# A change to a kernel

A Trainium2 kernel in raw Bass. Each change is traced through the code before it is run; then its result is given, and at the end why.

## The inputs

From the reference program:

~~~python
D_MODEL = 1024
BATCH = 1
SEQ = 512
DEPTH = 1
N_META = 16
D_MIX = D_MODEL
GLA_HEADS = 4
GLA_DK = D_MIX // 4 // GLA_HEADS
GLA_DV = D_MIX // 2 // GLA_HEADS
GLA_RANK = 16
GLA_TAU = 16.0
GLA_CHUNK = 64
GLA_PAD = GLA_CHUNK - N_META
SWA_HEADS = 8
SWA_KV_HEADS = 2
SWA_GROUP = SWA_HEADS // SWA_KV_HEADS
SWA_HD = D_MIX // 2 // SWA_HEADS
SWA_WINDOW = 128
SWA_BLOCK = 128
ROPE_DIM = SWA_HD // 4
ROPE_THETA = 500000.0
D_FF = 4 * D_MODEL
EPS = 1e-5
IN_SIZES = (GLA_HEADS * GLA_DK,
            GLA_HEADS * GLA_DK,
            GLA_HEADS * GLA_DV,
            GLA_HEADS * GLA_DV,
            GLA_RANK,
            SWA_HEADS * SWA_HD,
            SWA_KV_HEADS * SWA_HD,
            SWA_KV_HEADS * SWA_HD)
D_IN = sum(IN_SIZES)
MIX_WIDTH = D_MODEL
M_HEADS = 4
M_HEAD_DIM = (MIX_WIDTH // 2) // M_HEADS
M_WIDTH = M_HEADS * M_HEAD_DIM
CONV_WIDTH = 4
CHUNK = 64
D_HEADS = 4
D_HEAD_DIM = (MIX_WIDTH // 2) // (2 * D_HEADS)
D_WIDTH = D_HEADS * 2 * D_HEAD_DIM
def setup_inputs(seed=0):
    out = dict(first_inputs(seed))
    for name, value in second_inputs(seed + 1).items():
        if name != "x":
            out[name + "_2"] = value
    return out
def setup_inputs(seed=0):
    import zlib
    import numpy as np
    out = dict(_drawn_inputs(seed))
    spreads = {}
    factors = {'norm_mix_w': 3.104,
     'b_gate': 2.841,
     'gla_norm_w': 6.266,
     'sinks': 64.0,
     'norm_ff_w': 3.295,
     'final_norm_w': 2.853,
     'ada_b_2': 3.47,
     'norm1_g_2': 8.0,
     'conv_b_2': 48.141,
     'mlstm_norm_g_2': 8.0,
     'lambda_q1_2': 3.534,
     'lambda_k1_2': 3.298,
     'lambda_q2_2': 4.383,
     'lambda_k2_2': 3.769,
     'diff_norm_g_2': 8.0,
     'norm2_g_2': 8.0,
     'peer_w_query_2': 3.416,
     'peer_sub_keys_2': 3.419,
     'peer_u_2': 3.818,
     'peer_v_2': 3.409,
     'final_g_2': 8.394}
    for name, (base, spread) in spreads.items():
        noise = np.random.default_rng([zlib.crc32(name.encode()), seed]).standard_normal(out[name].shape)
        drawn = base * np.exp(spread * noise) if base else spread * noise
        out[name] = __import__('jax').numpy.asarray(drawn.astype(out[name].dtype))
    for name, factor in factors.items():
        out[name] = (out[name] * factor).astype(out[name].dtype)
    return out
~~~

## The kernel

This version passes the check below. Parts that the changes do not touch are left out, as marked.

~~~python
from contextlib import ExitStack
import numpy as np
import concourse.bass as bass
from concourse import mybir
F32 = mybir.dt.float32
U32 = mybir.dt.uint32
R32 = mybir.dt.float32r
BF16 = mybir.dt.bfloat16
ALU = mybir.AluOpType
ACT = mybir.ActivationFunctionType
AX = mybir.AxisListType.X
NT = 4
# ... lines 13 to 17 left out
COLS = [("ident", 128), ("mhalf", 4), ("mixw", 8), ("ffw", 8), ("n1g", 8), ("bgate", 2), ("adab", 48), ("ccol", 8),
        ("convw", 32), ("convb", 8), ("gbi", 1), ("gbf", 1), ("wgu", 256), ("cos", TA), ("sin", TA),
        ("rot", 128), ("masks", 8 * 128), ("wmask", 272), ("negm", 128), ("caus", 128), ("reset", TA),
        ("iota", 128), ("pidx", 1), ("sel", 512)]
COFF = {}
# ... lines 23 to 39 left out
NP_RING = 2
CW = 256
NU = 3
# ... lines 43 to 56 stand in the diff
class Marks(dict):
    counted = False
    def __missing__(self, key):
# ... lines 60 to 65 left out
class Lane:
    def __init__(self, e, own, sems, at):
        self.e, self.own, self.sems, self.at = e, own, sems, at
        self.n, self.passed, self.last = {}, {}, (None, 0)
    def mark(self, name=None, *key, by=1):
        name = name or self.own
        self.n[name] = self.n.get(name, 0) + by
        self.last = (self.sems[name], self.n[name])
        if name != self.own:
            self.at[(name, *key)] = self.last
        return self.sems[name], by
    def wait_ge(self, sem, value):
        if sem is not None and self.passed.get(sem.name, 0) < value:
            self.passed[sem.name] = value
            self.e.wait_ge(sem, value)
# ... lines 81 to 83 left out
STEPS = (
    "mm", "turn", "meta_t", "gl_mm", "gl_tr", "gl_st", "gl_o", "gl_ot", "sw_s", "sw_t", "sw_o", "adam", "ml_c",
    "ml_m", "ml_k", "ml_o", "df_s", "df_t", "df_o", "ot", "tk_s", "id_t", "w_t", "vm", "ada", "lo", "ms", "rows", "q",
    "qb", "lo_x", "meta_v", "ev_v", "gl_q", "gl_cp", "gl_dl", "gl_kh",
    "gl_S", "gl_og", "gl_ms", "gl_on", "sw_b", "sw_m", "sw_p", "mx_lo", "res", "adas", "ff_s", "ff_lo", "cv_0",
    "cv_y", "mg", "ml_b", "lam", "hn_s", "ml_d", "ml_w", "ml_h", "df_m", "df_p", "df_h", "o_lo", "tk_e", "tk_g",
# ... lines 90 to 93 left out
    "gw_t", "gw_c", "wn",
)
def build(nc, packs, rows, brows, x, meta, W, skT, ucols, utab, vtab, out):
    ctx = ExitStack()
    with ctx:
# ... lines 99 to 104 left out
        raw = sb("raw", NP_RING * 8 * CW)
        hres = sb("hres", 4096)
        cols = sb("cols", NCOL)
        rowb = sb("rowb", NROW)
        mod = sb("mod", 16)
        sm = sb("small", 640)
# ... lines 111 to 143 left out
        A2b = cols[:, COFF["masks"][0]:COFF["masks"][0] + 1024]
# ... lines 145 to 182 left out
        Qd, Kd = (co(1024).rearrange("p (a c) -> p a c", a=2) for _ in range(2))
# ... lines 184 to 205 left out
        csil = sm[:, 96:104]
        acc = [col("reset", 0, 256), col("reset", 256, 512)]
        ones = col("rot")
        sc1 = sm[:, 104:112]
        sc_ff.close()
        sc_2 = scope()
        big2 = sbs(sc_2, "big2", BIG2)
        c2 = Carve(big2, 0, BIG2)
# ... lines 214 to 231 left out
        Pd = [co2(512) for _ in range(4)]
        aTt = [co2(512).rearrange("p (j c) -> p j c", j=4) for _ in range(2)]
        ho4, sqb = co2(2048).rearrange("p (t c) -> p t c", t=NT), co2(2048)
        ac, emc = sm[:, 128:144], sm[:, 144:160]
        dn = sm[:, 160:164]
        sel = cols[0:4, COFF["sel"][0]:COFF["sel"][0] + 512]
        dg8 = sm[:, 300:428]
        lt, ls = sm[:, 208:272], sm[:, 272:276]
        sc_m2.close()
        sc_c = scope()
# ... lines 242 to 247 stand in the diff
        c3 = Carve(big2, 12288, BIG2)
        skw = c3(2048)
# ... lines 250 to 261 stand in the diff
        wT = c3(256).rearrange("p (i k) -> p i k", i=2)
        gwT = c3(256).rearrange("p (i k) -> p i k", i=2)
        i1T = c3(256)
        i2b = c3(128).bitcast(BF16).rearrange("p (i k) -> p i k", i=2)
        actT0 = c3(256)
        gw = dead("sel", 512).rearrange("p (t k) -> p t k", t=NT)
        eid = dead("wgu", 256).bitcast(U32).rearrange("p (i k) -> p i k", i=2)
        eidf = dead("rot", 128)
# ... lines 270 to 278 stand in the diff
        actT1 = sb("actT1", 256)
        Adt = Aj[:, :].rearrange("p (t j) -> p j t", j=JC)
        Atd = Aj[:, :].rearrange("p (t j) -> p t j", j=JC)
        un = [raw[:, i * 1024:(i + 1) * 1024].rearrange("p (k c) -> p k c", k=8) for i in range(NU)]
        hb = hres[:, 0:1024]
        qslot = lambda t: [big2[:, 4096 + t * 2048 + i * 1024:5120 + t * 2048 + i * 1024] for i in range(2)]
# ... lines 285 to 292 stand in the diff
        NG = len(gs)
        slot_at, times, follows = [], [], []
        free, count = [], [0] * NG
# ... lines 296 to 303 left out
        sems = {n: ctx.enter_context(nc.semaphore(n))
                for n in (*OWN, *LANDED, *STEPS, *(f"l_g{i}" for i in range(NG)))}
        at = Marks()
# ... lines 307 to 316 left out
        def raw_of(n):
            name, i = order[n]
            return raw[:, (n % NP_RING) * 2048:(n % NP_RING) * 2048 + W[name][i].shape[1]]
# ... lines 320 to 323 left out
        def beside(*gens):
            gens = list(gens)
            while gens:
                for g in list(gens):
                    if next(g, "end") == "end":
# ... lines 329 to 333 left out
        def both(*gens):
            gens = list(gens)
            while gens:
                for g in list(gens):
                    if next(g, "end") == "end":
# ... lines 339 to 341 left out
        def ada_upto(name, i):
            u = unit[name, i] + 1
            return sum(o[0] == "ada" for o in order[:next(n for n, o in enumerate(order) if unit.get(o) == u)])
        def gathered(st, t, k):
            n = STAGES.index((st, t)) * NB + k
            return slot_at[n], (sems[f"l_g{slot_at[n]}"], 16 * times[n])
        def gather_before(st, t, k):
            n = follows[STAGES.index((st, t)) * NB + k]
# ... lines 350 to 352 left out
            return ("dot", pt, n % NB) if ps == "U" else ("vm", pt, n % NB)
        def pace(st, t, i):
            for what, a, z, first, last in BESIDE[st, t]:
# ... lines 356 to 364 stand in the diff
            return sems[f"l_pan{n % NP_RING}"], 16 * (n // NP_RING + 1)
        def both_of(f, g):
            def h(t):
# ... lines 368 to 370 left out
        def tensor_program(e):
# ... lines 372 to 465 left out
            def rope(i):
                xap, _, _, key = ropes[i]
# ... lines 468 to 725 left out
            for k in range(8):
                o3, b, h4 = (hoM if k < 4 else hoD), k % 4, k % 4
                if k > 3:
                    P.wait_ge(*at["o_lo", k - 4])
                for t in range(NT):
                    ins = e.transpose(PS[b][:, t * 128:(t + 1) * 128], o3[:, t, h4 * 128:(h4 + 1) * 128], ident)
# ... lines 732 to 756 left out
                P.wait_ge(*at[held[b]])
            def turn(what, t, src, free):
                P.wait_ge(*at[held[4]])
# ... lines 760 to 766 stand in the diff
                    turn("gw_t", t, gw[:, t, :], ("gw_c", t))
            def dense(j):
                pair, c = j // 2, 256 * (j % 2)
# ... lines 770 to 787 left out
                                   rhs=Atd[:, 4 * g + q, :], start=True, stop=True)
                ins.then_inc(*P.mark("ex", r, g))
            def ext(s):
# ... lines 791 to 797 stand in the diff
                        c = (4 * g + q) % 128
                        ins = e.matmul(PS[6][:, q * 128:(q + 1) * 128], lhsT=identb[:, c:c + 1].to_broadcast([128, 128]),
                                       rhs=i2b[:, i, :], start=True, stop=True)
# ... lines 801 to 803 left out
            def beside_gathers(st, t, i):
                for what, a, z in pace(st, t, i):
                    if what == "topk":
                        a, z = scored(a), scored(z)
                    for n in range(a, z):
                        if what == "topk":
                            keys(*ranked(n))
                        elif what == "ids":
                            ids(RANKED[n])
                        elif what == "dense":
# ... lines 814 to 820 stand in the diff
                        beside_gathers(st, t, k)
                    P.wait_ge(*at["wgt", t])
                    turn("w_t", t, w_[:, t, :], ("w_c", t))
                    continue
                for m in range(32):
                    P.wait_ge(*at["wn", t, m // 2])
# ... lines 827 to 838 left out
        def vector_program(e):
# ... lines 840 to 876 left out
            def mean(st, eps):
                def f(t):
                    V.wait_ge(*at["ssq", st, t])
                    e.tensor_scalar(sm[:, t:t + 1], sm[:, t:t + 1], 1.0 / 1024.0, eps, ALU.mult, ALU.add
                                    ).then_inc(*V.mark("ms", st, t))
                return f
            def scaled(st, rows3):
                def f(t):
                    V.wait_ge(*at["rstd", st, t])
                    e.tensor_scalar(rows3[:, t, :], h3[:, t, :], sm[:, 8 + t:9 + t], None, ALU.mult
                                    ).then_inc(*V.mark("rows", st, t))
                return f
            def turned(st, scale, bias, q2):
                def f(t):
                    for g in range(2):
                        p = PS[6 + g][:, :].rearrange("p (k c) -> p k c", k=4)
                        q = q2[:, g * 512:(g + 1) * 512].rearrange("p (k c) -> p k c", k=4)
                        s_ = scale[:, 4 * g:4 * g + 4].rearrange("p (k o) -> p k o", o=1).to_broadcast([128, 4, 128])
# ... lines 895 to 899 left out
                        if bias is not None:
                            b_ = bias[:, 4 * g:4 * g + 4].rearrange("p (k o) -> p k o", o=1).to_broadcast([128, 4, 128])
# ... lines 902 to 920 left out
            e.tensor_scalar(sm[0:NM, 4:5], sm[0:NM, 4:5], 1.0 / 1024.0, 1e-5, ALU.mult, ALU.add).then_inc(*V.mark("meta_v", "m"))
            V.wait_ge(*at["meta_r", 2])
            e.tensor_scalar(mrow, mrow, sm[0:NM, 12:13], None, ALU.mult).then_inc(*V.mark("meta_v", "s"))
            mw = col("mixw").rearrange("p (k o) -> p k o", o=1).to_broadcast([128, 8, NM])
# ... lines 925 to 990 left out
            def gla():
# ... lines 992 to 1053 left out
                for c in range(NT):
# ... lines 1055 to 1063 left out
                    e.tensor_reduce(s4, sq.rearrange("p (h v) -> p h v", h=4), AX, ALU.add).then_inc(*V.mark())
# ... lines 1065 to 1073 left out
            def swa(g):
# ... lines 1075 to 1077 left out
                for n in range(NT):
# ... lines 1079 to 1089 left out
                    e.tensor_reduce(mx, Sa[:, :, w0:272], AX, ALU.max).then_inc(*V.mark())
# ... lines 1091 to 1261 left out
            def head_norm(i, o3, dst, gate, eps, s4, r4):
# ... lines 1263 to 1265 left out
                e.tensor_reduce(s4, sqb.rearrange("p (n c) -> p n c", c=128), AX, ALU.add).then_inc(*V.mark())
# ... lines 1267 to 1271 left out
                ov = o3.rearrange("p t (h c) -> p (t h) c", h=4)
                V.wait_ge(*at["hn_r", i, 3])
                e.tensor_tensor(ov, ov, r4.rearrange("p (n o) -> p n o", o=1).to_broadcast([128, 16, 128]), ALU.mult
# ... lines 1275 to 1277 left out
            def mlstm():
                for h in range(4):
# ... lines 1280 to 1296 left out
                    for pr in range(2):
# ... lines 1298 to 1311 left out
                        e.tensor_tensor(hoM[:, 2 * pr:2 * pr + 2, h * 128:(h + 1) * 128], p2[:, :, 0:128],
                                        d2.rearrange("p (t o) -> p t o", o=1).to_broadcast([128, 2, 128]), ALU.mult
                                        ).then_inc(*V.mark("ml_h", h, pr))
                        yield
                yield from head_norm("m", hoM, hoM, mo.rearrange("p t (h c) -> p (t h) c", h=4), 1e-6, sm[:, 176:192],
                                     sm[:, 192:208])
            def diff(i2):
                so = sm[:, 276 + 12 * i2:288 + 12 * i2]
                P0, P1 = Pd[2 * i2], Pd[2 * i2 + 1]
                b0, b1 = 3 + 2 * i2, 4 + 2 * i2
                for t in range(NT):
                    n = (t + 1) * 128
                    for h in (i2, i2 + 2):
# ... lines 1325 to 1328 left out
                        for p, b in ((0, b0), (1, b1)):
                            e.tensor_reduce(so[:, p:p + 1], PS[b][:, 0:n], AX, ALU.max).then_inc(*V.mark())
# ... lines 1331 to 1348 left out
            beside(head_norm("d", ho4, hoD, dg8.rearrange("p (o c) -> p o c", o=1).to_broadcast([128, 16, 128]), 1e-6,
                             sm[:, 428:444], sm[:, 444:460]))
# ... lines 1351 to 1357 left out
            def modulated(t):
                V.wait_ge(*at["rstd", "N", t])
                e.scalar_tensor_tensor(out=h2[:, t, :], in0=h3[:, t, :], scalar=sm[:, 8 + t:9 + t], in1=A2b, op0=ALU.mult,
# ... lines 1361 to 1365 left out
            def top16(vals, src, idx, done=None):
                e.max(vals[:, 0:8], src).then_inc(*V.mark())
                V.wait_ge(*V.last)
                e.max_index(idx[:, 0:8], vals[:, 0:8], src).then_inc(*V.mark())
                V.wait_ge(*V.last)
                e.match_replace(src, vals[:, 0:8], src, -3.0e38).then_inc(*V.mark())
                V.wait_ge(*V.last)
# ... lines 1373 to 1425 stand in the diff
                e.tensor_copy(sm[:, 128:136], fv[:, :, 0]).then_inc(*V.mark())
                V.wait_ge(*V.last)
                e.tensor_tensor(gv_, fv, sm[:, 128:136].rearrange("p (h o) -> p h o", o=1).to_broadcast([128, 8, 16]), ALU.subtract
                                ).then_inc(*V.mark("tk_g", t, 0))
                V.wait_ge(*at["tk_x", t])
                e.tensor_reduce(sm[:, 136:144], gv_, AX, ALU.add).then_inc(*V.mark())
                V.wait_ge(*V.last)
                e.reciprocal(sm[:, 136:144], sm[:, 136:144]).then_inc(*V.mark())
                V.wait_ge(*V.last)
                e.tensor_tensor(gv_, gv_, sm[:, 136:144].rearrange("p (h o) -> p h o", o=1).to_broadcast([128, 8, 16]), ALU.mult
                                ).then_inc(*V.mark("tk_g", t, 1))
# ... lines 1437 to 1440 left out
            first_head(7)
            def take_ids(t):
                V.wait_ge(*at["id_t", t])
# ... lines 1444 to 1452 stand in the diff
                    return
                pr = g // 2 - 1
                iot = iotaf[:, r * JC:(r + 1) * JC].rearrange("p (o j) -> p o j", o=1).to_broadcast([128, 8, JC])
                own = i1T[:, 8 * pr:8 * pr + 8].rearrange("p (c o) -> p c o", o=1).to_broadcast([128, 8, JC])
                V.wait_ge(*V.last)
                e.tensor_tensor(jm.rearrange("p (c j) -> p c j", j=JC), iot, own, ALU.is_equal).then_inc(*V.mark())
                V.wait_ge(*V.last)
                V.wait_ge(*at["ex", r, 2 * pr + 1])
                e.tensor_tensor(jm, jm, PS[(5, 7)[pr % 2]][:, :], ALU.mult).then_inc(*V.mark("ex_p", (r, pr)))
                V.wait_ge(*V.last)
                e.tensor_reduce((actT0, actT1)[r][:, 8 * pr:8 * pr + 8], jm.rearrange("p (c j) -> p c j", j=JC), AX, ALU.add
                                ).then_inc(*V.mark())
                if r and pr % 16 == 15:
                    i = pr // 16
                    c = slice(128 * i, 128 * (i + 1))
# ... lines 1468 to 1471 left out
                    V.wait_ge(*at["wn", i, 15])
                    e.tensor_tensor(wT[:, i, :], actT0[:, c], gwT[:, i, :], ALU.mult).then_inc(*V.mark("w_c", 2 + i))
            def finish(t):
                V.wait_ge(*at["vm", t, 127])
                V.wait_ge(*V.last)
                for hf in range(2):
                    ins = e.tensor_tensor(jk2[:, hf * 512:(hf + 1) * 512], PS[hf][:, :], g2b[:, hf * 512:(hf + 1) * 512], ALU.mult)
# ... lines 1479 to 1482 left out
                e.tensor_tensor(hb, hb, jk2, ALU.add).then_inc(*V.mark())
                V.wait_ge(*V.last)
                e.tensor_tensor_reduce(out=jk2, in0=hb, in1=hb, scale=1.0, scalar=0.0, op0=ALU.mult, op1=ALU.add,
                                       accum_out=sm[:, 0:1]).then_inc(*V.mark())
                V.wait_ge(*V.last)
                e.tensor_scalar(sm[:, 0:1], sm[:, 0:1], 1.0 / 1024.0, 1e-6, ALU.mult, ALU.add).then_inc(*V.mark("fin_m", t))
            def finish_out(t):
# ... lines 1490 to 1496 stand in the diff
                        if what == "topk":
                            next(rankings)
                        elif what == "ids":
# ... lines 1500 to 1506 stand in the diff
                        if t and k == 0:
                            finish(0)
                        if t and k == 40:
                            finish_out(0)
                        i, landed = gathered(st, t, k)
                        V.wait_ge(*landed)
# ... lines 1513 to 1518 stand in the diff
                    e.tensor_tensor(w_[:, t, :], w_[:, t, :], gw[:, t, :], ALU.mult).then_inc(*V.mark("wgt", t))
                    V.wait_ge(*at["w_t", t])
# ... lines 1521 to 1530 left out
        def scalar_program(e):
# ... lines 1532 to 1537 left out
            def rounded(u):
                o = next(o for o in unit if unit[o] == u)
                n = slot_of[o]
                hi, _ = halves_of(o)
# ... lines 1542 to 1545 left out
                e.activation(hi, raw_of(n), ACT.Copy).then_inc(*A.mark("hi", u))
# ... lines 1547 to 1549 left out
            def sums(st, junk, after):
                def f(t):
                    A.wait_ge(*after(t))
                    A.wait_ge(*A.last)
                    e.activation(junk, h3[:, t, :], ACT.Square, accum_out=sm[:, t:t + 1]).then_inc(*A.mark("ssq", st, t))
                return f
            def halves(st, s, q2, after):
                def f(t):
                    for g in range(2):
                        p = (PS[6 + g][:, :] if q2 is None else q2[:, g * 512:(g + 1) * 512]).rearrange("p (k c) -> p k c", k=4)
                        A.wait_ge(*at[after, st, t, g])
                        if st == "N" and t >= 2:
                            e.activation(h2T[g][:, :, (t - 2) * 128:(t - 1) * 128], p, ACT.Copy).then_inc(*A.mark())
                        e.activation(s.xh3[:, 4 * g:4 * g + 4, t * 128:(t + 1) * 128], p, ACT.Copy).then_inc(*A.mark("hi_x", st, t, g))
# ... lines 1564 to 1567 left out
            e.activation(sa.xh[:, 8 * TA:NX], zpad, ACT.Copy).then_inc(*A.mark())
            e.activation(sa.xl[:, 8 * TA:NX], zpad, ACT.Copy).then_inc(*A.mark())
            stA = [sums("A", junkA, lambda t: (sems[f"l_x{t}"], 16)), None, None, halves("A", sa, qA, "q")]
            for t in range(NT + 3):
                step(stA, t)
                if t == 0:
                    e.dma_start(cols[:, cut0:NCOL], packs[:, cut0:NCOL]).then_inc(sems["l_pack1"], 16)
                    e.dma_start(rowb[:, :], rows.to_broadcast([128, NROW])).then_inc(sems["l_rows"], 16)
# ... lines 1576 to 1579 left out
            e.activation(junkA[0:NM, :], mrow, ACT.Square, accum_out=sm[0:NM, 4:5]).then_inc(*A.mark("meta", 1))
            A.wait_ge(*at["meta_v", "q"])
            e.activation(sa.xh3[:, :, TX:TA], qm, ACT.Copy).then_inc(*A.mark("meta", "h"))
            fence(0)
            A.wait_ge(sems["l_pack1"], 16)
            def evict(key, dst, z, c0, c1_, fn=ACT.Copy):
                A.wait_ge(*at[("mm", *key)])
                e.activation(dst, PS[bank_of[key]][0:z, c0:c1_], fn).then_inc(*A.mark("ev_a", *key))
            def evict_rows(key, dst, c, n=CW, take=0, fn=ACT.Copy):
# ... lines 1589 to 1612 left out
            def gla():
# ... lines 1614 to 1635 left out
                e.activation(sm[:, 16:24], bc[:, :, 127], ACT.Exp, scale=1.0 / 16.0).then_inc(*A.mark("gl_el", 2))
# ... lines 1637 to 1654 left out
            def swa(g):
                Sa, PT, B, p0 = Sg[g], PTg[g], (4 + 2 * g, 5 + 2 * g), 64 * g
                mx, ng, Z, es_ = (sm[:, 64 + 16 * g + 4 * i:68 + 16 * g + 4 * i] for i in range(4))
                for n in range(NT):
# ... lines 1659 to 1667 left out
                    for bi, c0, w in [(0, 0, 128)] * (n > 0) + [(1, 128, 128), (2, 256, NM)]:
# ... lines 1669 to 1672 left out
                        e.activation(PT[bi][0:w, 0:512], PS[b][0:w, :], ACT.Copy).then_inc(*A.mark("sw_c", g, n, bi))
# ... lines 1674 to 1676 left out
                    e.activation(mixT[p0:p0 + 64, 4:8, n * 128:(n + 1) * 128], PS[b][p0:p0 + 64, :].rearrange("p (j c) -> p j c", j=4),
                                 ACT.Copy).then_inc(*A.mark("sw_x", g, n))
# ... lines 1679 to 1682 left out
            for k in range(8):
                e.activation(sb_.xh3[:, k, 0:TX], mixT[:, k, :], ACT.Copy).then_inc(*A.mark("mx_hi", k))
# ... lines 1685 to 1695 left out
            for i, dst in enumerate((g1b, B2b[:, :], A2b, g2b[:, :], n2row)):
                e.dma_start(dst, brows[:, i * 1024:(i + 1) * 1024].to_broadcast([128, 1024])).then_inc(sems["l_bro"], 16)
            stH = [sums("H1", jkH, lambda t: at["ev_v", "ff2", 3, 3, t]), sums("H", jkH, lambda t: at["rows", "H1", t]), None, None,
                   halves("H", sb_, qH, "qb")]
            for q in range(4):
                for i in range(4):
                    panel("ff1", 4 * q + i)
                    for j in range(2):
# ... lines 1704 to 1713 left out
                        e.activation(AH[:, f, :], w2, ACT.Copy).then_inc(*A.mark("ff_hi", q, f))
# ... lines 1715 to 1722 left out
            for i in range(4):
                panel("w2", i)
                for j in range(2):
# ... lines 1726 to 1729 left out
                    e.activation(ub[:, ch % 2, 3:515], PS[bank_of[key]][:, :], ACT.Copy).then_inc(*A.mark("cv_u", *key))
# ... lines 1731 to 1734 left out
            for i, name, dst, fn in ((10, "dv", dv, ACT.Copy), (12, "mo", mo, ACT.Sigmoid)):
# ... lines 1736 to 1749 left out
            def head_norm(i, o3):
                A.wait_ge(*at["hn_in", i])
                e.activation(sqb, o3.rearrange("p t c -> p (t c)"), ACT.Square).then_inc(*A.mark("hn_a", i))
# ... lines 1753 to 1766 left out
            def diff(i2):
                so = sm[:, 276 + 12 * i2:288 + 12 * i2]
                b0, b1 = 3 + 2 * i2, 4 + 2 * i2
                prev = None
                for t in range(NT):
                    n = (t + 1) * 128
                    for h in (i2, i2 + 2):
# ... lines 1774 to 1785 left out
                        e.activation(aTt[i2].rearrange("p j c -> p (j c)")[:, 0:n], PS[b0][:, 0:n], ACT.Copy
# ... lines 1787 to 1794 left out
            for k in range(8):
                A.wait_ge(*at["ot", k])
                e.activation(sc_.xh3[:, k, 0:TX], PS[k % 4][:, :], ACT.Copy).then_inc(*A.mark("o_hi", k))
# ... lines 1798 to 1800 left out
            order_of_keys = [(0, h) for h in range(8)] + [ranked(n) for n in range(24)]
            def keys(t, h):
                n = order_of_keys.index((t, h))
                A.wait_ge(*at["tk_s", t, h])
                if n > 1:
                    A.wait_ge(*at[("tk_f", *order_of_keys[n - 2])])
                e.activation(sS[h % 2], PS[4][:, 0:256], ACT.Copy).then_inc(*A.mark("tk_c", t, h))
            def weights(t):
# ... lines 1809 to 1814 stand in the diff
                    evict(("wq", 2 * i + a, 0), qT[:, :, 2 * i + a, :], 128, 0, TX)
# ... lines 1816 to 1822 stand in the diff
                    if pair == JC // 2:
                        A.wait_ge(*at["ex", 0, 63])
                    A.wait_ge(*at["dn", j])
                    jl = 2 * pair % JC
                    e.activation(Adt[:, jl:jl + 2, :], PS[2 + pair % 2][:, :].rearrange("p (j t) -> p j t", j=2), ACT.Copy
                                 ).then_inc(*A.mark("dv", pair))
            def ext(s):
                r, g = divmod(s, 65)
# ... lines 1831 to 1838 left out
                elif r:
                    pass
                if r and g in (33, 64):
                    i = 0 if g == 33 else 1
                    c = slice(128 * i, 128 * (i + 1))
                    A.wait_ge(*at["dot", 2 + i, 127])
                    e.activation(actT0[:, c], actT0[:, c], ACT.Gelu).then_inc(*A.mark("gelu", 2 + i))
            def take_gates(t):
                if t >= 2:
                    A.wait_ge(*at["gw_t", t])
                    e.activation(gwT[:, t - 2, :], PS[4][:, 0:128], ACT.Copy).then_inc(*A.mark("gw_c", t))
            def beside_gathers(st, t, i):
                for what, a, z in pace(st, t, i):
                    if what == "topk":
                        for n in range(scored(a), scored(z)):
# ... lines 1854 to 1861 stand in the diff
                            dense(n)
                        else:
                            ext(n)
            def windows(t, s):
# ... lines 1866 to 1868 left out
                    A.wait_ge(*at[("vm", t, 8 * s - 9) if s > 1 else ("vm", t - 1, 119 + 8 * s)])
                e.activation(dst, wT[:, t % 2, :].rearrange("p (j m) -> p j m", j=4)[:, :, 2 * s:2 * s + 2], ACT.Copy
                             ).then_inc(*A.mark("wn", t, s))
# ... lines 1872 to 1877 stand in the diff
                    continue
                for m in range(32):
                    if m == 0:
# ... lines 1881 to 1884 left out
        def gpsimd_program(e):
            G = Lane(e, "pool", sems, at)
            def fence(k):
                at["fence", k, "pool"] = G.last
                G.wait_ge(*G.last)
                for x in ("vec", "act", "pe"):
                    G.wait_ge(*at["fence", k, x])
            def power(dst, src, p, n):
                return e.tensor_tensor(dst, src, mh[0:p, 0:n], ALU.pow)
            def rstd(st):
                def f(t):
                    G.wait_ge(*at["ms", st, t])
                    power(sm[:, 8 + t:9 + t], sm[:, t:t + 1], 128, 1).then_inc(*G.mark("rstd", st, t))
                return f
            G.wait_ge(sems["l_pack0"], 16)
            for t in range(NT + 3):
                step([None, rstd("A"), None, None], t)
            G.wait_ge(*at["meta_v", "m"])
            power(sm[0:NM, 12:13], sm[0:NM, 4:5], NM, 1).then_inc(*G.mark("meta_r", 2))
            fence(0)
            fence(1)
            def gla():
# ... lines 1907 to 1910 left out
                def decay(i):
                    s = LEVELS[i]
                    b3 = bxf.rearrange("p (n s) -> p n s", s=2 * s)
                    if i:
                        G.wait_ge(*at["gl_ex", i - 1])
                    e.tensor_tensor(Df.rearrange("p (n s) -> p n s", s=2 * s), b3,
                                    b3[:, :, s - 1:s].to_broadcast([128, 512 // s, 2 * s]), ALU.subtract).then_inc(*G.mark("gl_d", i))
                e.memset(Am, 0.0).then_inc(*G.mark())
                e.memset(St, 0.0).then_inc(*G.mark("gl_z", 0))
                decay(0)
                for li in range(nl + 1):
                    if li < nl:
                        k_in = Ks if (li + 1) % 2 else Kd
                        G.wait_ge(*at["gl_ex", li])
                        if li > 0:
                            G.wait_ge(*at["gl_mm", li - 1, NT - 1])
                        e.tensor_tensor(k_in, gkT, Efv, ALU.mult).then_inc(*G.mark("gl_k", li + 1))
# ... lines 1928 to 1932 left out
                ss4, r4 = sm[:, 32:48], sm[:, 48:64]
                for c in range(NT):
                    G.wait_ge(*at["gl_ms", c])
                    power(r4[:, 4 * c:4 * c + 4], ss4[:, 4 * c:4 * c + 4], 128, 4).then_inc(*G.mark("gl_r", c))
# ... lines 1937 to 1947 left out
            def head_norm(i, s4, r4):
                for k in range(4):
                    G.wait_ge(*at["hn_s", i, k])
                    power(r4[:, 4 * k:4 * k + 4], s4[:, 4 * k:4 * k + 4], 128, 4).then_inc(*G.mark("hn_r", i, k))
            head_norm("m", sm[:, 176:192], sm[:, 192:208])
            fence(6)
            head_norm("d", sm[:, 428:444], sm[:, 444:460])
# ... lines 1955 to 1958 left out
            e.memset(win, 0.0).then_inc(*G.mark())
# ... lines 1960 to 1965 left out
            def gather(st, t, k, idx):
                i, _ = gathered(st, t, k)
                before = gather_before(st, t, k)
                for m in (fresh[i] if before is None else (at[before],)):
                    G.wait_ge(*m)
                e.indirect_dma_start(gs[i], None, utab if st == "U" else vtab, bass.IndirectOffsetOnAxis(ap=idx, axis=0)
                                     ).then_inc(sems[f"l_g{i}"], 16)
            def rstd_out(t):
                G.wait_ge(*at["fin_m", t])
                power(sm[:, 8:9], sm[:, 0:1], 128, 1).then_inc(*G.mark("fin_r", t))
            for st, t in STAGES:
                for k in range(NB):
# ... lines 1978 to 1984 stand in the diff
                        G.wait_ge(*at["id_c", t])
                        gather(st, t, k, eidT[:, t, 32 * j + m:32 * j + m + 1])
            rstd_out(NT - 1)
        def sync_program(e):
# ... lines 1989 to 2012 left out
            for j in range(NJ):
                if j >= NU:
                    D.wait_ge(*at["dn", j - NU])
                e.dma_start(raw[:, (j % NU) * 1024:(j % NU + 1) * 1024], ucols[:, j * 1024:(j + 1) * 1024]
# ... lines 2017 to 2025 left out
        at.counted = True
        block = ctx.enter_context(nc.Block())
        @block.sync
        def _(e):
            sync_program(e)
        @block.scalar
        def _(e):
            scalar_program(e)
        @block.gpsimd
        def _(e):
            gpsimd_program(e)
        @block.vector
        def _(e):
            vector_program(e)
        @block.tensor
        def _(e):
            tensor_program(e)
def shape_constants():
# ... lines 2044 to 2074 left out
    c["iota"] = np.tile(np.arange(128, dtype=np.float32), (128, 1))
# ... lines 2076 to 2093 left out
    A = np.asarray
# ... lines 2095 to 2124 left out
    P = {
        "w1": [pad(glr)] + cut(gq) + cut(gk) + cut(sqp) + [np.concatenate([sk_, sv_], 1)] + cut(gv_) + cut(gr_),
        "wo1": cut(wop),
        "ff1": cut(ff1),
        "ff2": [ff2[q * 1024:(q + 1) * 1024, h * CW:(h + 1) * CW] for q in range(4) for h in range(4)],
        "ada": cut(ada),
# ... lines 2131 to 2152 left out
~~~

## The check

Each version is built for the chip and then run in the instruction-level simulator with its race detector on. The run must end, and the outputs must be finite and agree with the reference within bounds. A version can fail by a data race, a semaphore race, a deadlock, NaN or inf, wrong values, a read of memory that it has not written, or a refusal by the build. The simulator fills memory that was never written with NaN and refuses most reads of bytes that still belong to an earlier tile.

## Change 1, to the kernel above

~~~diff
--- before.py
+++ after.py
@@ -43,14 +43,14 @@
 JC = 64
 NJ = 128
 NB = 128
-RANKED = (2, 3, 1)
+RANKED = (0, 2, 3, 1)
 BESIDE = {
-    ("U", 0): [("topk", 0, 18, 4, 124), ("dense", 0, 56, 0, 127)],
-    ("V", 0): [("topk", 18, 72, 0, 31), ("ids", 0, 1, 5, 5), ("ids", 1, 2, 19, 19), ("dense", 56, 64, 0, 7),
-               ("ext", 0, 33, 7, 31)],
-    ("U", 1): [("ids", 2, 3, 8, 8), ("ext", 33, 65, 0, 44), ("dense", 64, 106, 45, 127)],
-    ("V", 1): [("dense", 106, 128, 0, 13), ("ext", 65, 106, 14, 31)],
-    ("V", 2): [("ext", 106, 130, 0, 10)],
+    ("U", 0): [("topk", 0, 22, 10, 124), ("ids", 0, 1, 12, 12), ("ids", 1, 2, 122, 122), ("dense", 0, 64, 0, 127)],
+    ("V", 0): [("topk", 22, 40, 0, 14), ("topk", 40, 60, 15, 31), ("ids", 2, 3, 17, 17), ("ext", 0, 33, 1, 15),
+               ("ext", 33, 65, 18, 31)],
+    ("U", 1): [("ids", 3, 4, 8, 8), ("dense", 64, 124, 0, 127)],
+    ("V", 1): [("dense", 124, 128, 0, 2), ("ext", 65, 118, 3, 31)],
+    ("V", 2): [("ext", 118, 130, 0, 6)],
     ("V", 3): [],
 }
 STAGES = (("U", 0), ("V", 0), ("U", 1), ("V", 1), ("V", 2), ("V", 3))
@@ -242,6 +242,9 @@
         sc_ = Split(sc_c, "c")
         h2 = big2[:, 0:4096].rearrange("p (t d) -> p t d", t=NT)
         qT = big2[:, 4096:12288].rearrange("p (t a c) -> p t a c", t=NT, a=16)
+        es = big2[:, 16712:16840]
+        fhf = big2[:, 16840:16904].bitcast(BF16)
+        sif = big2[:, 16904:16968].bitcast(BF16).rearrange("p (a h k) -> p a h k", a=2, h=4)
         gtmp, j2 = big2[:, 16712:16968], big2[:, 14336:15360]
         dead = lambda name, n, at=0: cols[:, COFF[name][0] + at:COFF[name][0] + at + n]
         h2T = [rowb[:, o:o + 1024].rearrange("p (k c) -> p k c", k=4) for o in (0, 2048)]
@@ -250,12 +253,9 @@
         sk = skw.rearrange("p (a c) -> p a c", a=16)
         svv = c3(32).rearrange("p (a k) -> p a k", a=2)
         siv = c3(32).bitcast(U32).rearrange("p (a k) -> p a k", a=2)
-        sif = c3(32).rearrange("p (a k) -> p a k", a=2)
         fv = c3(128).rearrange("p (h k) -> p h k", h=8)
         fpo = c3(128).bitcast(U32)
-        fhi = c3(32).bitcast(U32)
-        fhf = c3(32)
-        es = c3(32)
+        fhi = c3(128).bitcast(U32)
         act = c3(256).rearrange("p (i k) -> p i k", i=2)
         w_ = c3(256).rearrange("p (i k) -> p i k", i=2)
         eidT = c3(512).bitcast(U32).rearrange("p (t k) -> p t k", t=NT)
@@ -270,9 +270,11 @@
         jk2 = dead("cos", 1024)
         win = dead("wmask", 1024)
         sS = [A2b[:, 0:256], A2b[:, 256:512]]
-        cand, oh, jm = A2b[:, 512:768], A2b[:, 512:1024], A2b[:, 512:1024]
+        cand, jm = A2b[:, 512:768], A2b[:, 512:1024]
+        oh = jk2.bitcast(BF16)
         iota, iotaf, pidx = col("iota", 0, 16), col("iota"), col("pidx")
         identb = sm[:, 464:528].bitcast(BF16)
+        iotab = sm[:, 528:536].bitcast(BF16)
         sc_c.close()
         Aj = sb("Aj", 256 * JC)
         Ir = sb("Ir", 1024)
@@ -285,8 +287,8 @@
         gs, comes = [], []
         for n, slots in ((0, [B2b[:, :], big2[:, 2048:3072], big2[:, 3072:4096], hres[:, 1024:2048], hres[:, 2048:3072],
                               hres[:, 3072:4096]]),
-                         (6, [raw[:, 3072:4096]]), (7, qslot(0)), (176, qslot(2)), (256, qslot(3)),
-                         (288, [*qslot(1), skw[:, 0:1024], skw[:, 1024:2048]])):
+                         (6, [raw[:, 3072:4096]]), (7, qslot(0)), (128, qslot(2)), (200, qslot(3)),
+                         (264, [*qslot(1), skw[:, 0:1024], skw[:, 1024:2048]])):
             for g in slots:
                 gs.append(g)
                 comes.append(n)
@@ -356,9 +358,10 @@
                 if first <= i <= last:
                     yield what, a + (z - a) * (i - first) // (last - first + 1), a + (z - a) * (i - first + 1) // (last - first + 1)
         def ranked(n):
-            return RANKED[n // 8], n % 8
+            return RANKED[n // 8 + 1], n % 8
         def scored(n):
-            return min(-(-n // 3) + 1, 24) if n else 0
+            b, r = divmod(n, 20)
+            return min(8 * b + ((r + 1) // 2 if r <= 8 else 4 + max(0, r - 9) // 2) + 1, 24) if n else 0
         ropes = [(sqT[:, i, :], 0, TX, ("ev_v", "sq", i, 0)) for i in range(4)]
         ropes += [(skT1[:, 0:TX], 0, TX, ("ev_v", "sk", 0)), (skT1[:, TX:TA], TX, TA, ("ev_v", "sk", 1))]
         def landed_panel(n):
@@ -760,7 +763,7 @@
                 held[4] = free
                 e.transpose(PS[4][:, 0:128], src, ident).then_inc(*P.mark(what, t))
             def ids(t):
-                P.wait_ge(*at["tk_e", t, 7])
+                P.wait_ge(*at["tk_e", t, 1])
                 turn("id_t", t, eidf, ("id_c", t))
                 if t >= 2:
                     P.wait_ge(*at["tk_g", t, 1])
@@ -791,7 +794,7 @@
                 r, g = divmod(s, 65)
                 if g < 64:
                     i, t = g // 32, 2 + g // 32
-                    P.wait_ge(*at["tk_e", t, 7])
+                    P.wait_ge(*at["tk_e", t, 1])
                     if s:
                         P.wait_ge(*at[("ex_a", r, g - 1) if g else ("ex_a", r - 1, 63)])
                     for q in range(4):
@@ -814,7 +817,6 @@
                             dense(n)
                         else:
                             ext(n)
-            ids(0)
             for st, t in STAGES:
                 if st == "U":
                     for k in range(NB):
@@ -1373,53 +1375,73 @@
                 e.max(vals[:, 8:16], src).then_inc(*V.mark())
                 V.wait_ge(*V.last)
                 e.max_index(idx[:, 8:16], vals[:, 8:16], src).then_inc(*(V.mark(*done) if done else V.mark()))
-            def topk_parts(t, h):
+            def rank_keys(t, h):
                 ss_ = sS[h % 2]
                 V.wait_ge(*at["tk_c", t, h])
                 for p in range(2):
                     V.wait_ge(*V.last)
                     top16(svv[:, p, :], ss_[:, p * 128:(p + 1) * 128], siv[:, p, :], ("tk_f", t, h) if p else None)
-                yield
-                V.wait_ge(*V.last)
-                e.tensor_copy(sif, siv).then_inc(*V.mark())
+            def rank_pairs(t, h):
+                V.wait_ge(*V.last)
+                e.tensor_copy(sif[:, :, h % 4, :], siv).then_inc(*V.mark())
                 e.tensor_tensor(cand.rearrange("p (i j) -> p i j", i=16),
                                 svv[:, 0, :].rearrange("p (k o) -> p k o", o=1).to_broadcast([128, 16, 16]),
                                 svv[:, 1, :].rearrange("p (o k) -> p o k", o=1).to_broadcast([128, 16, 16]), ALU.add
                                 ).then_inc(*V.mark())
                 V.wait_ge(*V.last)
-                fpo_h = fpo[:, 16 * h:16 * h + 16]
-                top16(fv[:, h, :], cand, fpo_h)
+                top16(fv[:, h, :], cand, fpo[:, 16 * h:16 * h + 16])
+            def decode(t, f):
+                places = fpo[:, 64 * f:64 * f + 64]
+                V.wait_ge(*at["wn", "iota"])
+                V.wait_ge(*V.last)
+                e.tensor_scalar(fhi[:, 0:64], places, 4, None, ALU.logical_shift_right).then_inc(*V.mark())
+                e.tensor_scalar(fhi[:, 64:128], places, 15, None, ALU.bitwise_and).then_inc(*V.mark())
+                V.wait_ge(*V.last)
+                e.tensor_copy(fhf, fhi).then_inc(*V.mark())
+                V.wait_ge(*V.last)
+                o3 = oh.rearrange("p (n i) -> p n i", i=16)
+                e.tensor_tensor(o3, fhf.rearrange("p (n o) -> p n o", o=1).to_broadcast([128, 128, 16]),
+                                iotab.rearrange("p (o i) -> p o i", o=1).to_broadcast([128, 128, 16]), ALU.is_equal).then_inc(*V.mark())
+                V.wait_ge(*V.last)
+                o4 = oh.rearrange("p (a n i) -> p a n i", a=8, i=16)
+                e.tensor_tensor(o4, o4, sif.rearrange("p a h (o k) -> p (a h) o k", o=1).to_broadcast([128, 8, 16, 16]), ALU.mult
+                                ).then_inc(*V.mark())
                 yield
                 V.wait_ge(*V.last)
-                e.tensor_scalar(fhi[:, 0:16], fpo_h, 4, None, ALU.logical_shift_right).then_inc(*V.mark())
-                e.tensor_scalar(fhi[:, 16:32], fpo_h, 15, None, ALU.bitwise_and).then_inc(*V.mark())
-                V.wait_ge(*V.last)
-                e.tensor_copy(fhf, fhi).then_inc(*V.mark())
-                V.wait_ge(*V.last)
-                e.tensor_tensor(oh.rearrange("p (n i) -> p n i", i=16), fhf.rearrange("p (n o) -> p n o", o=1).to_broadcast([128, 32, 16]),
-                                iota.rearrange("p (o i) -> p o i", o=1).to_broadcast([128, 32, 16]), ALU.is_equal).then_inc(*V.mark())
-                V.wait_ge(*V.last)
-                o4 = oh.rearrange("p (a n i) -> p a n i", a=2, i=16)
-                e.tensor_tensor(o4, o4, sif.rearrange("p a (o k) -> p a o k", o=1).to_broadcast([128, 2, 16, 16]), ALU.mult
-                                ).then_inc(*V.mark())
-                V.wait_ge(*V.last)
-                e.tensor_reduce(es, oh.rearrange("p (n i) -> p n i", i=16), AX, ALU.add).then_inc(*V.mark())
+                e.tensor_reduce(es, o3, AX, ALU.add).then_inc(*V.mark())
                 V.wait_ge(*V.last)
                 if t:
-                    V.wait_ge(*at["id_t", (0, *RANKED)[RANKED.index(t)]])
-                e.scalar_tensor_tensor(out=eidf[:, 16 * h:16 * h + 16], in0=es[:, 0:16], scalar=128.0, in1=es[:, 16:32], op0=ALU.mult,
-                                       op1=ALU.add).then_inc(*V.mark())
+                    V.wait_ge(*at["id_t", RANKED[RANKED.index(t) - 1]])
+                c = slice(64 * f, 64 * f + 64)
+                e.scalar_tensor_tensor(out=eidf[:, c], in0=es[:, 0:64], scalar=128.0, in1=es[:, 64:128], op0=ALU.mult, op1=ALU.add
+                                       ).then_inc(*V.mark())
                 V.wait_ge(*V.last)
                 if t < 2:
-                    e.tensor_copy(eid[:, t, 16 * h:16 * h + 16], eidf[:, 16 * h:16 * h + 16]).then_inc(*V.mark("tk_e", t, h))
+                    e.tensor_copy(eid[:, t, c], eidf[:, c]).then_inc(*V.mark("tk_e", t, f))
                 else:
-                    e.tensor_copy(i2b[:, t - 2, 16 * h:16 * h + 16], es[:, 16:32]).then_inc(*V.mark("tk_e", t, h))
-                if h == 7:
-                    topk_end(t)
+                    e.tensor_copy(i2b[:, t - 2, c], es[:, 64:128]).then_inc(*V.mark("tk_e", t, f))
                 yield
+            def ranking_parts():
+                for n in range(24):
+                    t, h = ranked(n)
+                    rank_keys(t, h)
+                    yield
+                    rank_pairs(t, h)
+                    yield
+                    if h % 4 == 3:
+                        d = decode(t, h // 4)
+                        next(d)
+                        yield
+                        next(d)
+                        if h == 7:
+                            topk_end(t)
+                        yield
             def first_head(h):
-                for _ in topk_parts(0, h):
-                    pass
+                rank_keys(0, h)
+                rank_pairs(0, h)
+                if h % 4 == 3:
+                    for _ in decode(0, h // 4):
+                        pass
             def topk_end(t):
                 gv_ = gw[:, t, :].rearrange("p (h k) -> p h k", h=8)
                 V.wait_ge(*V.last)
@@ -1444,9 +1466,10 @@
                 e.tensor_copy(eidT[:, t, :], PS[4][:, 0:128]).then_inc(*V.mark("id_c", t))
                 if t >= 2:
                     V.wait_ge(*V.last)
-                    e.tensor_scalar(fpo, eidT[:, t, :], 7, None, ALU.logical_shift_right).then_inc(*V.mark())
+                    own = i1T[:, (t - 2) * 128:(t - 1) * 128]
+                    e.tensor_scalar(own.bitcast(U32), eidT[:, t, :], 7, None, ALU.logical_shift_right).then_inc(*V.mark())
                     V.wait_ge(*V.last)
-                    e.tensor_copy(i1T[:, (t - 2) * 128:(t - 1) * 128], fpo).then_inc(*V.mark())
+                    e.tensor_copy(own, own.bitcast(U32)).then_inc(*V.mark())
             def ext(s):
                 r, g = divmod(s, 65)
                 if g < 2 or g % 2:
@@ -1490,7 +1513,7 @@
                 V.wait_ge(*at["fin_r", t])
                 e.scalar_tensor_tensor(out=hb, in0=hb, scalar=sm[:, 8:9], in1=row("fg"), op0=ALU.mult, op1=ALU.mult
                                        ).then_inc(*V.mark("fin_o", t))
-            rankings = (None for n in range(24) for _ in topk_parts(*ranked(n)))
+            rankings = ranking_parts()
             def beside_gathers(st, t, i):
                 for what, a, z in pace(st, t, i):
                     for n in range(a, z):
@@ -1500,7 +1523,6 @@
                             take_ids(RANKED[n])
                         elif what == "ext":
                             ext(n)
-            take_ids(0)
             for st, t in STAGES:
                 if st == "U":
                     for k in range(NB):
@@ -1513,6 +1535,8 @@
                         V.wait_ge(*V.last)
                         e.tensor_tensor_reduce(out=jk2, in0=gs[i], in1=h2[:, t, :], scale=1.0, scalar=0.0, op0=ALU.mult, op1=ALU.add,
                                                accum_out=act[:, t, k:k + 1]).then_inc(*V.mark("dot", t, k))
+                        if (t, k) == (0, 8):
+                            topk_end(0)
                         beside_gathers(st, t, k)
                     V.wait_ge(*at["gelu", t])
                     V.wait_ge(*V.last)
@@ -1809,6 +1833,7 @@
                 A.wait_ge(*at["tk_g", t, 0])
                 e.activation(gw[:, t, :], gw[:, t, :], ACT.Exp).then_inc(*A.mark("tk_x", t))
             e.activation(identb, ident, ACT.Copy).then_inc(*A.mark())
+            e.activation(iotab, iota, ACT.Copy).then_inc(*A.mark("wn", "iota"))
             for i in range(8):
                 panel("wq", i, last=(i == 7))
                 for a in range(2):
@@ -1816,7 +1841,6 @@
                 if i:
                     keys(0, i - 1)
             keys(0, 7)
-            weights(0)
             def dense(j):
                 if j % 2:
                     pair = j // 2
@@ -1854,8 +1878,8 @@
                             keys(*ranked(n))
                     for n in range(a, z):
                         if what == "topk":
-                            if n % 24 == 23:
-                                weights(RANKED[n // 24])
+                            if n % 20 == 19:
+                                weights(RANKED[n // 20 + 1])
                         elif what == "ids":
                             take_gates(RANKED[n])
                         elif what == "dense":
@@ -1872,6 +1896,8 @@
             for st, t in STAGES:
                 if st == "U":
                     for k in range(NB):
+                        if (t, k) == (0, 8):
+                            weights(0)
                         beside_gathers(st, t, k)
                     A.wait_ge(*at["dot", t, 127])
                     e.activation(w_[:, t, :], act[:, t, :], ACT.Gelu).then_inc(*A.mark("gelu", t))
@@ -1978,7 +2004,7 @@
                     if (st, t, k) == ("U", 1, 32) or (t >= 2 and k == 40):
                         rstd_out(t - 1)
                     if st == "U":
-                        G.wait_ge(*at["tk_e", t, k // 16])
+                        G.wait_ge(*at["tk_e", t, k // 64])
                         gather(st, t, k, eid[:, t, k:k + 1])
                     else:
                         m, j = divmod(k, 4)
~~~

### Trace

Step 1. The diff, hunk by hunk.
- RANKED gains a leading 0, and BESIDE is re-paced: 60 "topk" units instead of 72, "ids" 0 to 4, new "dense" and "ext" ranges.
- `es`, `fhf`, `sif` move from the c3 carve to big2[16712:16968]. `fhi` becomes 128 words.
- `oh` moves from A2b to `jk2.bitcast(BF16)`. `iotab` is new at sm[528:536].
- Gather slots enter at 128, 200 and 264 instead of 176, 256 and 288.
- `ranked` and `scored` are rewritten.
- PE `ids` and `ext` wait on ("tk_e", t, 1), and the up-front `ids(0)` is removed.
- `topk_parts` splits into `rank_keys`, `rank_pairs`, `decode` (64 places at once) and `ranking_parts`.
- `take_ids` writes its shift result into i1T instead of fpo.
- `rankings` becomes `ranking_parts()`, and the up-front `take_ids(0)` goes.
- `topk_end(0)` and `weights(0)` move to U0, k=8. ACT writes iotab.
- GpSimd gathers wait on ("tk_e", t, k // 64).

Step 2. Unit count. Each of 24 heads yields twice, and every fourth head yields twice more: 48 + 12 = 60. BESIDE gives 22 + 18 + 20 = 60. A token tile takes 20 units. Within a tile, 0 to 7 are heads 0 to 3, 8 and 9 are decode f=0, 10 to 17 are heads 4 to 7, and 18 and 19 are decode f=1. `n % 20 == 19` puts `weights` beside the unit that runs `topk_end`. These agree.

Step 3. `scored`. scored(1)=min(0+1+1)=2, scored(8)=4+1=5, scored(10): 4+0+1=5, scored(11)=4+1+1=6, scored(20)=9, scored(22)=10, scored(60)=24. Unit 10 is head 4, and keys 0 to 4 are then present. Unit 20 needs key 8, which is among scored(21)=10 keys. ACT waits for `tk_f` of two heads earlier, which a past unit has marked. No cycle appears in this pacing.

Step 4. Start-up order. The vector engine runs `topk_end(0)` after the dot at k=8. It marks ("tk_g",0,0) and waits for tk_x, which ACT's `weights(0)` marks at its own k=8 after tk_g 0. PE runs `ids(0)` at k=12 after ("tk_e",0,1), which `first_head(7)` marks. The first pipelined decode waits for ("id_t",0), since RANKED.index(2)-1 is 0. `topk_end(0)` reads fv before the k=10 and later heads overwrite it. The order holds.

Step 5. Names and operands. iotab is marked by ACT as ("wn","iota"), and `decode` waits for it. `siv` [128,2,16] goes to sif[:, :, h % 4, :], the same shape. `oh` has 2048 bf16, and fhf 128 × 16 = 2048. The reduce writes fp32 `es` of 128 words. The SBUF operands are legal for VectorE. sm[528:536] lies inside 640 and beyond identb's 464:528.

Step 6. Who else writes `oh`? `jk2 = dead("cos", 1024)` is 1024 fp32 words, so `oh` covers exactly all of it. The U stages run `e.tensor_tensor_reduce(out=jk2, in0=gs[i], in1=h2[:, t, :], ...)` on the same engine for every k. Question: can a dot fall inside the life of `oh`? `decode` fills `oh`, multiplies by sif, then has `yield`. Only after that does it run `e.tensor_reduce(es, o3, ...)`. `ranking_parts` does `next(d)`, `yield`, `next(d)`, so the two halves are units 8 and 9.

Step 7. The k of those units in U0, from ("topk", 0, 22, 10, 124): the upper end at i is 22*(i-9)//115. Unit 8 needs it to reach 9: i-9 ≥ 48, so k=57. Unit 9 needs 10: i-9 ≥ 53, so k=62. `beside_gathers` comes after the dot of its k, so dots 58, 59, 60, 61 and 62 run in between. Each replaces all 4096 bytes per partition of jk2. Units 18 and 19 fall at i-9 = 100 and 105, so k=109 and k=114, with five dots between as well. The reduce of tile 2 therefore reads products of utab rows and h2 as bf16 pairs on every schedule. The engine waits `V.last` throughout, so this is ordered and no race is reported.

Step 8. What those bits are. An fp32 product's upper half is a sensible bf16. Its lower half is essentially arbitrary mantissa bits. About one arbitrary 16-bit pattern in 256 has an all-ones exponent, meaning inf or NaN. Each partition has 1024 lower halves, so about four are non-finite, and about 500 across 128 partitions. The rest reach up to about 1e38. `es` for tile 2 therefore receives NaN and inf. The next instruction gives `eidf = es*128 + es`, and i2b takes `es[:, 64:128]`.

Step 9. Downstream. eidf is transposed through the PE into PS[4] and copied to eidT as U32. The V gathers of t=2 use eidT as row indices, which may be any number. An out-of-bounds gather or wrong values could follow, but later than the non-finite `es`. The Trainium skill does not say how a NaN converts to an integer.

Step 10. The new home of `es`. The c3 carve in words: 2048+32+32+128+128+128+256+256+512+256+256+256+128 = 4416, so actT0 starts at 12288+4416 = 16704 and ends at 16960. The old total was the same. `es` is 16712:16840, inside actT0, and so are fhf and most of sif. Is actT0 live while ranking goes on? In V0, ext 0 to 33 runs at k 1 to 15 and writes `actT0[:, 8 * pr:8 * pr + 8]` up to column 127. Units 40 to 60 run at k 15 to 31 and write `es` over columns 8 to 135. These exact column sums are lost, and later ext writes also fall on live sif. This is a second certain fault, giving wrong values for tiles 1, 2 and 3. It is same-engine order again, not a race.

Step 11. Other moved places. `take_ids` converts i1T in place with equal 4-byte elements and a wait between, which is harmless. fhi has room for both 64-word halves. V-stage decodes of tiles 3 and 1 have no printed dot between halves. Lines 1521 to 1530 are left out and nothing is inferred from them.

Step 12. Ranking. The earliest fault is the clobbered `oh` in U0 between k=57 and k=62. It is certain on every schedule and gives non-finite `es` almost surely. The actT0 overlap comes later, in V0. The forecast is NaN or inf on the way, with plain wrong values as the nearest alternative should the non-finite numbers be swallowed by the comparisons and the integer conversion.

Verdict before the run: it produces NaN or inf (chance of passing: 3 in 100).

### Result

The version produced NaN or inf.

~~~text
NonfiniteError: cols has 471 nan elements, 0.1796722412109375%
~~~

## Trying a fix

Steps 7 and 8 find it: 0.1796722412109375% makes 471 of 262144 elements, 128 partitions × 2048 bf16, the whole of `oh` inside `cols`, near the 512 predicted. The patch also mends step 10's overlap of `es`, `fhf` and `sif` with `actT0`.

~~~diff
--- before.py
+++ after.py
@@ -243,7 +243,4 @@
         h2 = big2[:, 0:4096].rearrange("p (t d) -> p t d", t=NT)
         qT = big2[:, 4096:12288].rearrange("p (t a c) -> p t a c", t=NT, a=16)
-        es = big2[:, 16712:16840]
-        fhf = big2[:, 16840:16904].bitcast(BF16)
-        sif = big2[:, 16904:16968].bitcast(BF16).rearrange("p (a h k) -> p a h k", a=2, h=4)
         gtmp, j2 = big2[:, 16712:16968], big2[:, 14336:15360]
         dead = lambda name, n, at=0: cols[:, COFF[name][0] + at:COFF[name][0] + at + n]
@@ -256,5 +253,6 @@
         fv = c3(128).rearrange("p (h k) -> p h k", h=8)
         fpo = c3(128).bitcast(U32)
-        fhi = c3(128).bitcast(U32)
+        sif = c3(64).bitcast(BF16).rearrange("p (a h k) -> p a h k", a=2, h=4)
+        fhf = c3(64).bitcast(BF16)
         act = c3(256).rearrange("p (i k) -> p i k", i=2)
         w_ = c3(256).rearrange("p (i k) -> p i k", i=2)
@@ -273,4 +271,5 @@
         cand, jm = A2b[:, 512:768], A2b[:, 512:1024]
         oh = jk2.bitcast(BF16)
+        fhi, es = A2b[:, 768:896].bitcast(U32), A2b[:, 896:1024]
         iota, iotaf, pidx = col("iota", 0, 16), col("iota"), col("pidx")
         identb = sm[:, 464:528].bitcast(BF16)
@@ -1399,4 +1398,5 @@
                 V.wait_ge(*V.last)
                 e.tensor_copy(fhf, fhi).then_inc(*V.mark())
+                yield
                 V.wait_ge(*V.last)
                 o3 = oh.rearrange("p (n i) -> p n i", i=16)
@@ -1407,5 +1407,4 @@
                 e.tensor_tensor(o4, o4, sif.rearrange("p a h (o k) -> p (a h) o k", o=1).to_broadcast([128, 8, 16, 16]), ALU.mult
                                 ).then_inc(*V.mark())
-                yield
                 V.wait_ge(*V.last)
                 e.tensor_reduce(es, o3, AX, ALU.add).then_inc(*V.mark())
~~~

`oh` is now filled and reduced within one unit, so no dot intervenes. Only `fhf` crosses the yield; it and `sif` take the 128 carved words of `fhi`, leaving `actT0` in place. `fhi` and `es` live within single units in the part of A2b that `jm` shares. Units stay at 60. The risk left is a further fault behind the NaN, in the pacing or in the earlier gather slots. Chance of passing: 86 in 100.

The patched version deadlocked.

~~~text
DeadlockException: Deadlock detected!
simulate(): machine quiescent with 8 timeline(s) still parked — deadlock:
  Core 0: ACT waits for PE, PE waits for ACT.
  Core 0: ACT is stuck at I-1672 (EventSemaphore, just before kernel.py:1830): tk_s (Sem139) is 18 and must be >= 19. PE I-18262 (Matmult, kernel.py:747) would add 1, but comes 10 instructions after I-18251, where PE is stuck; 14 more instructions would add to it.
  Core 0: PE is stuck at I-18251 (EventSemaphore, just before kernel.py:777): dv (Sem230) is 27 and must be >= 28. ACT I-1675 (Activation, kernel.py:1850) would add 1, but comes 2 instructions after I-1672, where ACT is stuck; 36 more instructions would add to it.
[cut]
~~~

### A second try, on top of the first

The first fault is gone: no NaN shows, and a pacing fault hidden behind it does. `scored(18)`, `scored(19)`, `scored(20)`, `scored(21)` give 9, 10, 9, 10, so single units in U0 issue key 9 at k=109 and again at k=119. With the eight first keys these are `tk_s` 18 and 19, under one name. ACT at k=109 looks up the later mark and waits for 19. PE has marked 18 and goes on to dense j=58 at k=117, which is stuck on `dv` 28, the copy of pair 27. ACT would make that copy at k=111, behind its wait. Step 3 did not sample 19. The change's `max(0, r - 9) // 2` reaches 5 at r=19 although four heads remain; capping the heads of a tile at 8 makes `scored` monotonic for every program.

~~~diff
--- before.py
+++ after.py
@@ -361,5 +361,5 @@
         def scored(n):
             b, r = divmod(n, 20)
-            return min(8 * b + ((r + 1) // 2 if r <= 8 else 4 + max(0, r - 9) // 2) + 1, 24) if n else 0
+            return min(8 * b + ((r + 1) // 2 if r <= 8 else min(8, 4 + max(0, r - 9) // 2)) + 1, 24) if n else 0
         ropes = [(sqT[:, i, :], 0, TX, ("ev_v", "sq", i, 0)) for i in range(4)]
         ropes += [(skT1[:, 0:TX], 0, TX, ("ev_v", "sk", 0)), (skT1[:, TX:TA], TX, TA, ("ev_v", "sk", 1))]
~~~

Units 17 to 20 of a tile now all give 9 keys, so key 9 is issued once, at k=119, and `tk_s` 18 is its only mark. Each head still has its key before its unit. The 24 ranked keys come once each, in order, for PE and ACT alike. Values after tile 2's decode have not yet been compared, so a slot or carve fault there is the remaining risk. Chance of passing: 88 in 100.

The patched version passed the check.

The pass confirms the new place of `yield` and the cap together. It does not show that moving `es`, `fhf` and `sif` was needed, and the patched version was not run on a chip. It cures both faults and keeps the batched `decode`; beside the cap, the division of work between its units and the places of its scratch change. "Only `fhf` crosses the yield" is false: `sif` is multiplied after it too. Step 8 predicted about 500 non-finite elements, not the 512 that the first try names. Pinning the `dv` wait to j=58 leans on a left-out line.

## Why change 1 failed

Scratch that an interleaved generator shares with other instructions of its engine must not be live across a `yield` during which one of them writes it. The rule comes from the code: in U0 `beside_gathers` resumes `rankings` between dots, and every dot has `out=jk2`. Before the change `oh` lay in A2b[512:1024], apart from `jk2`, and was filled and reduced in one unit, so neither a dot nor `jm` could come between.

The second rule concerns pacing. Ranges cut as `scored(a)` to `scored(z)` cover each key once only if `scored` never falls from one cut to the next; such a fall makes the next rise repeat keys. PE and ACT look a mark up by name, so a repeated key leaves the count of its last issue under that name. The former `-(-n // 3) + 1` never fell. A chip would be harmed too: the overwrite is real and ordered on one engine, and the two engines would wait for each other.

The trace in hindsight. The forecast was right. Steps 6 and 7 decided it; k=57, 62, 109 and 114 recount correctly, and step 8's estimate was close.

Step 3's "No cycle appears in this pacing" is false: it sampled `scored` on both sides of 19 but not there, and the first repair then ran into the deadlock that this hid.

Step 10's overlap stands by the code: the carve recounts to 4416 and `es` covers actT0 columns 8 to 135. The patched version keeps `es`, `fhf` and `sif` out of actT0, but no run had the overlap as its only fault, so its effect is not shown.

To carry over. When a generator that is interleaved with other work moves its scratch onto a shared buffer, list what the same engine issues across each `yield` and check whether it writes that buffer. Evaluate a rewritten pacing function at every step next to a block boundary, for monotonicity.
